# A change to a kernel

A Trainium2 kernel in raw Bass. Each change is traced through the code before it is run; then its result is given, and at the end why.

## The inputs

From the reference program:

~~~python
D_MODEL = 1024
BATCH = 1
SEQ = 256
DEPTH = 2
N_MEM = 256
EPS = 1e-6
DA_HEADS = 8
DA_HEAD_DIM = 64
DA_V_DIM = 2 * DA_HEAD_DIM
DA_WIDTH = DA_HEADS * DA_V_DIM
DA_QK_COLS = DA_HEADS * 2 * DA_HEAD_DIM
DA_LAMBDA_STD = 0.1
Q_BLOCK = 128
SSM_EXPAND = 2
SSM_INNER = SSM_EXPAND * D_MODEL
SSM_HEAD_DIM = 64
SSM_HEADS = SSM_INNER // SSM_HEAD_DIM
SSM_GROUPS = 4
SSM_STATE = 128
SSM_CONV = 5
SSM_CHUNK = 128
SSM_BC_COLS = SSM_GROUPS * SSM_STATE
SSM_CONV_CH = SSM_INNER + 2 * SSM_BC_COLS
SSM_DT_COLS = 2 * SSM_HEADS
DT_MIN = 0.001
DT_MAX = 0.1
XA_HEADS = 4
XA_HEAD_DIM = D_MODEL // XA_HEADS
XA_WIDTH = XA_HEADS * XA_HEAD_DIM
N_BRANCH = 3
GATE_COLS = N_BRANCH * D_MODEL
IN_SIZES = (DA_QK_COLS, DA_QK_COLS, DA_WIDTH, SSM_INNER, SSM_CONV_CH, SSM_DT_COLS, XA_WIDTH, GATE_COLS)
IN_COLS = sum(IN_SIZES)
BRANCH_IN = DA_WIDTH + SSM_INNER + XA_WIDTH
FFN_HIDDEN = -(-8 * D_MODEL // (3 * 256)) * 256
kernel_name = "hybrid_diffattn_bimamba2_memxattn_encoder"
~~~

The reference program's inputs, by name, type and shape:

~~~text
x: float32 [1, 256, 1024]
mem: float32 [1, 256, 1024]
mix_norm_g: float32 [2, 1024]
w_in: float32 [2, 1024, 12352]
da_lambda_q1: float32 [2, 64]
da_lambda_k1: float32 [2, 64]
da_lambda_q2: float32 [2, 64]
da_lambda_k2: float32 [2, 64]
da_subln_g: float32 [2, 128]
ssm_conv_w: float32 [2, 5, 3072]
ssm_conv_b: float32 [2, 3072]
ssm_dt_bias: float32 [2, 2, 32]
ssm_A_log: float32 [2, 2, 32]
ssm_D: float32 [2, 32]
ssm_norm_g: float32 [2, 2048]
mem_norm_g: float32 [2, 1024]
w_mem_kv: float32 [2, 1024, 2048]
w_branch: float32 [2, 4096, 1024]
w_out: float32 [2, 1024, 1024]
ffn_norm_g: float32 [2, 1024]
w_ffn_in: float32 [2, 1024, 5632]
w_ffn_out: float32 [2, 2816, 1024]
final_norm_g: float32 [1024]
~~~

## The kernel

This version passes the check below. Parts that the changes do not touch are left out, as marked.

~~~python
import math
from contextlib import ExitStack
import concourse.bass as bass
from concourse import mybir
F32 = mybir.dt.float32
F32R = mybir.dt.float32r
BF16 = mybir.dt.bfloat16
U32 = mybir.dt.uint32
ACT = mybir.ActivationFunctionType
ALU = mybir.AluOpType
AX = mybir.AxisListType
P = 128
D = 1024
T = 256
NT = T // P
KT = D // P
# ... lines 17 to 25 left out
FFN = 2816
FT = FFN // P
# ... lines 28 to 34 left out
RING = 4
LOOKAHEAD = 3
UT = 2
UC = 512
# ... lines 39 to 42 left out
def layer_groups():
# ... lines 44 to 46 left out
    g += [("k", 1, 4, "T"), ("v", 1, 4, "N"), ("xbc", 2, 4, "T"), ("z", 3, 4, "N"), ("z", 0, 4, "N")]
    g += [("z", 1, 4, "N"), ("gate0", 0, 4, "N"), ("z", 2, 4, "N"), ("br0", 0, 4, "N"), ("xbc", 3, 4, "T")]
    g += [("gate0", 1, 4, "N"), ("br0", 1, 4, "N"), ("gate2", 0, 4, "N"), ("br2", 0, 4, "N"), ("gate2", 1, 4, "N")]
# ... lines 50 to 56 stand in the diff
FIRST_UNIT = [sum(x[2] for x in GROUPS[:i]) for i in range(len(GROUPS))]
UNITS = sum(x[2] for x in GROUPS)
NGROUPS = len(GROUPS)
UNIT_GROUP = [i for i, x in enumerate(GROUPS) for _ in range(x[2])]
assert UNITS % RING == 0 and NGROUPS % 2 == 0
GI = {(x[0], x[1]): i for i, x in enumerate(GROUPS)}
N_FFN = FT // 2
CONV_ORDER = (4, 5, 0, 1, 2, 3)
DA_BANK = (3, 3, 3, 3)
XS_BANK = (0, 1, 0, 1, 0, 0, 0, 0)
SSM_BANK = (0, 1, 0, 1, 0, 1, 2, 3)
def layer_plan():
    plan = {engine: {} for engine in ("sp", "pe", "act", "dve", "pool")}
    def put(u, engine, kind, i=0):
        plan[engine].setdefault(u, []).append((kind, i))
    def first(kind, b):
        return FIRST_UNIT[GI[kind, b]]
    late = {("q", 0): 1, ("z", 0): 2, ("k", 1): 1, ("z", 2): 1, ("v", 0): 2, ("xbc", 1): 1, ("z", 3): 2}
    for g, (kind, b, units, _) in enumerate(GROUPS):
        if kind == "mk":
            put(FIRST_UNIT[g] + units + 1, "dve", "mk", g)
        if kind in ("mv", "xq", "q", "k", "v", "xbc", "z", "gate0", "gate1", "gate2"):
# ... lines 79 to 188 left out
    u = first("ffn", 0)
    put(u, "pe", "ffn_turn", 1)
    put(u, "act", "ffn_high", 1)
    put(u, "dve", "ffn_low", 1)
    put(u + 1, "dve", "ffn_sum")
# ... lines 194 to 199 stand in the diff
    put(u + 7, "dve", "mem_rstd")
    for b in range(4):
        put(u + 9 + 2 * b, "pe", "mem_turn", b)
        put(u + 10 + 2 * b, "act", "mem_high", b)
        put(u + 10 + 2 * b, "dve", "mem_low", b)
    put(first("down", 1) + 9, "dve", "fin_bias")
    return plan
PLAN = layer_plan()
def pool_splits(u):
# ... lines 209 to 215 stand in the diff
          side_uses):
    ctx = ExitStack()
    with ctx:
        def sb(name, cols, dtype=F32):
            return ctx.enter_context(nc.sbuf_tensor(name, [P, cols], dtype))
# ... lines 221 to 227 stand in the diff
        with nc.sbuf_tensor("actLf", [P, 32 * T], F32) as actLf:
            pass
        actL_t = sb("actL", 32 * T, F32R)
        raw_t = sb("w_raw", RING * UT * UC)
        wH_t, wL_t = sb("wH", RING * UT * UC, F32R), sb("wL", RING * UT * UC, F32R)
        regA, regB, scr = sb("regA", 6144), sb("regB", 6144), sb("scr", 6400)
        dts = sb("dts", 5 * P)
        aH_t, aL_t = sb("aH", P, F32R), sb("aL", P, F32R)
# ... lines 236 to 238 left out
        ident = sb("ident", P)
        upR, loR, onesR = (sb(n, P, F32R) for n in ("upR", "loR", "onesR"))
        cs_rows = nc.dram_tensor("cs_rows", (NT, 2 * SH, P), F32, kind="Internal").ap()
        small = sb("small", 96)
        gmem = sb("gmem", 8 * DEPTH)
        junk = sb("junk", UC, BF16)
        slopes = sb("slopes", 2 * P, BF16)
# ... lines 246 to 252 stand in the diff
        wL = wL_t[:, :].rearrange("p (s k c) -> p s k c", s=RING, k=UT)
        DA_A, SSM_A, XA_A, MEM_A, MRG_A = 0, 8, 24, 24, 0
        mkT, mvN, xqT = v3(actHf[:, T * (SSM_A + 8):T * (SSM_A + 16)], KT), v3(regA[:, 2048:4096], NT), v3(regA[:, 4096:6144], KT)
# ... lines 256 to 264 left out
        rdiag, rstd = v3(regB[:, 2048:2304], NT), regB[:, 2304:2560]
# ... lines 266 to 277 left out
        cb = [scr[:, 2560:3072], scr[:, 3072:3584]]
        cbprod = v3(regA[:, 4096:5120], SG)
        csT = scr[:, 4624:4752]
        ytmp = scr[:, 0:512]
        xsd = [scr[:, 512:1024], scr[:, 1024:1536]]
        xw = [regA[:, 5632:6144], scr[:, 1536:2048]]
# ... lines 284 to 289 stand in the diff
        dt_e, dt_u, dt_x, dt_l, dt_c = (scr[:, P * i:P * (i + 1)] for i in range(5))
        dtT = scr[0:64, 640:896]
        ones = onesR[:, :].bitcast(F32)
# ... lines 293 to 302 left out
        rs = [small[:, 40 + 4 * i:44 + 4 * i] for i in range(2)]
        nl = [small[:, 48 + 2 * i:50 + 2 * i] for i in range(2)]
        ss, sr = small[:, 56:64], small[:, 64:72]
# ... lines 306 to 312 stand in the diff
        raw_in = [sem(f"raw_in{s}") for s in range(RING)]
        h_done = [sem(f"h_done{s}") for s in range(RING)]
        l_done = [sem(f"l_done{s}") for s in range(RING)]
        unit_used = [sem(f"unit_used{s}") for s in range(RING)]
        psum_free = [sem(f"psum_free{i}") for i in range(2)]
        side_free = [sem(f"side_free{i}") for i in range(4)]
        tri_ready, ident_ready, ones_ready = sem("tri_ready"), sem("ident_ready"), sem("ones_ready")
        par_turned, lam_sum, lam_exp = (sem(n) for n in ("par_turned", "lam_sum", "lam_exp"))
        mem_diag, mem_bcast, mem_turned, mem_h, mem_ready, mem_std = (sem(n) for n in (
            "mem_diag", "mem_bcast", "mem_turned", "mem_h", "mem_ready", "mem_std"))
        x_half = sem("x_half")
        sq_done, sum_done, std_done, hn_done, h_turned, hh_done, h_ready = (sem("norm_" + n) for n in (
            "sq", "sum", "std", "scaled", "turned", "h", "ready"))
        f_turned, f_high, f_ready, f_sq, f_sum, f_std, f_diag, f_row = (sem("ffn_" + n) for n in (
            "turned", "h", "ready", "sq", "sum", "std", "diag", "row"))
        sp_pace, pe_pace = sem("sp_pace"), sem("pe_pace")
        xa_sc, xa_max, xa_exp, xa_p, xa_turned, xa_copied, xa_pv, xa_h, xa_y = (sem("xa_" + n) for n in (
            "sc", "max", "exp", "p", "turned", "copied", "pv", "h", "y"))
        da_sc, da_max, da_exp, da_att, da_turned, da_copied, da_pv, da_sd, da_n, da_yt, da_h, da_y = (
            sem("da_" + n) for n in ("sc", "max", "exp", "att", "turned", "copied", "pv", "sd", "n",
                                     "yt", "h", "y"))
        conv_done, silu_done, xs_turned, xs_ready = (sem(n) for n in (
            "conv_done", "silu_done", "xs_turned", "xs_ready"))
        dt_copied, dt_turned, dt_abs, dt_exp, dt_u1, dt_ln, a_ready, cs_done, cs_sub, cs_exp, dt_ready = (sem(n) for n in (
            "dt_copied", "dt_turned", "dt_abs", "dt_exp", "dt_u1", "dt_ln", "a_ready", "cs_done", "cs_sub", "cs_exp", "dt_ready"))
        cb_done, cb_ready, diff_done, exp_done, m_done, diag_done = (sem("ssm_" + n) for n in (
            "cb", "cb_ready", "diff", "exp", "m", "diag"))
        rowf_in = [sem(f"rowf_in{b}") for b in range(len(RF))]
        rowb_in = [sem(f"rowb_in{b}") for b in range(len(RB))]
        cst_turned, cst_copied, cst_stored, log_done = (sem(n) for n in (
            "cst_turned", "cst_copied", "cst_stored", "dt_log"))
        base_ready, fwd_done = sem("dt_base"), sem("ssm_fwd")
        slope_ready = sem("slope_ready")
        prod_done, cbdiag_done, dgain_done = sem("cb_prod"), sem("cb_diag"), sem("d_gain")
        xw_done, off_done, xsd_done, y_done, sd_done, n_done, yt_done, gh_done, ssm_y = (
# ... lines 348 to 355 stand in the diff
        w_in_v = w_in.rearrange("l (k p) c -> l p k c", p=P)
        w_kv_v = w_mem_kv.rearrange("l (k p) c -> l p k c", p=P)
        w_br_v = w_branch.rearrange("l (k p) c -> l p k c", p=P)
# ... lines 359 to 361 left out
        def cols(view, lay, k, col, n=UC):
            return view[lay, :, k:k + UT, col:col + n]
        def unit_source(lay, g, c):
# ... lines 365 to 372 left out
            if kind in ("out", "outb"):
                return cols(w_out_v, lay, k + (4 if kind == "outb" else 0), UC * b)
            if kind.startswith("br"):
                first = {"br0": 0, "br1": 8, "br2": 24}[kind]
                return cols(w_br_v, lay, first + k, UC * b)
            col = {"xq": XQ0, "q": DA_Q, "k": DA_K, "v": DA_V, "xbc": XBC0, "z": Z0, "gate0": GATE0,
                   "gate1": GATE0 + D, "gate2": GATE0 + 2 * D}[kind]
# ... lines 380 to 385 stand in the diff
            return lay * (NGROUPS // 2) + g // 2 + 2
        def wait_full(eng, lay, g):
            u = FIRST_UNIT[g] + GROUPS[g][2] - 1
            eng.wait_ge(unit_used[u % RING], use(lay, u) + 2)
        def wait_evacuated(eng, lay, kind, b):
            g = GI[kind, b]
            eng.wait_ge(psum_free[g % 2], used_after(lay, g))
        def each_step(engine, unit_fn, evac_fn, step_fn):
            u = 0
            while u < UNITS:
                g = UNIT_GROUP[u]
                c = u - FIRST_UNIT[g]
                unit_fn(u, g, c)
                if c == GROUPS[g][2] - 1:
                    evac_fn(g)
                for step in PLAN[engine].get(u, []):
                    step_fn(*step)
                u += 1
# ... lines 404 to 409 left out
        def _(sp):
# ... lines 411 to 414 left out
            def load(lay, u):
# ... lines 416 to 422 left out
                sp.wait_ge(l_done[slot], n + 1)
                sp.sem_inc(sp_pace, 1)
                if kind == "ffn":
                    dst = raw[:, slot].rearrange("p k (s c) -> p k s c", s=2)
# ... lines 427 to 429 left out
                elif kind == "dt":
                    dst = raw[:, slot].rearrange("p k c -> p (k c)")[:, 0:256].rearrange("p (k c) -> p k c", k=4)
                    sp.dma_start(dst, w_in_v[lay, :, 4 * c:4 * c + 4, DT0:DT0 + 64]).then_inc(raw_in[slot], 32)
                else:
                    src = unit_source(lay + u // UNITS, g, c)
                    sp.dma_start(raw[:, slot], src).then_inc(raw_in[slot], 32)
# ... lines 436 to 446 left out
            for lay in range(DEPTH):
                def step(lay, kind, i):
                    if kind == "mem_load" and lay < DEPTH - 1:
                        sp.wait_ge(y_done, 8 * lay + 8)
                        sp.sem_inc(sp_pace, 1)
                        for part in range(2):
                            load_mem(part)
                    elif kind == "rows":
                        g, c, hf = tick(i)
                        if i == 0:
                            sp.wait_ge(cst_stored, 16 * lay + 16)
                            sp.wait_ge(xa_pv, XH * lay + XH)
                        elif i >= len(RF):
                            sp.wait_ge(diff_done, 16 * lay + i - len(RF) + 1)
                        if i == 1:
                            sp.sem_inc(sp_pace, 1)
                            sp.wait_ge(cbdiag_done, lay + 1)
                        elif i >= len(RB):
                            sp.wait_ge(diag_done, 16 * lay + i - len(RB) + 1)
                        sp.sem_inc(sp_pace, 1)
                        q = slice(HPG * g + 4 * hf, HPG * g + 4 * hf + 4)
                        sp.dma_start(RF[i % len(RF)], cs_rows[c, q, :].partition_broadcast(P)
                                     ).then_inc(rowf_in[i % len(RF)], 16)
                        q = slice(SH + HPG * g + 4 * hf, SH + HPG * g + 4 * hf + 4)
                        sp.dma_start(RB[i % len(RB)], cs_rows[c, q, :].partition_broadcast(P)
                                     ).then_inc(rowb_in[i % len(RB)], 16)
                each_step("sp", lambda u, g, c: load(lay, u + LOOKAHEAD), lambda g: None, lambda *s: step(lay, *s))
            sp.wait_ge(hid_ready, N_FFN * DEPTH)
# ... lines 475 to 479 left out
        def _(pe):
            side = [0, 0, 0, 0]
            def take(lay, bank):
                pe.wait_ge(side_free[bank], lay * side_uses[bank] + side[bank] + 1)
                side[bank] += 1
            def mm(o, l, r, first, last):
                return nc.tensor.matmul(o, l, r, start=first, stop=last, skip_group_check=True)
# ... lines 487 to 517 left out
            def wait_operand(lay, kind, b, c):
# ... lines 519 to 532 left out
                elif kind == "outb" and b == 0:
                    pe.wait_ge(mrg_ready, 4 * lay + c + 3)
                elif kind == "down" and b == 0:
                    pe.wait_ge(hid_ready, N_FFN * lay + c + 1)
# ... lines 537 to 542 stand in the diff
                wait_operand(lay, kind, b, c)
                pe.wait_ge(h_done[slot], use(lay, u) + 1)
                aH_, aL_, a0 = operand(kind)
                first_unit, last_unit = c == 0 and kind != "outb", c == units - 1 and kind != "out"
                if layout == "T":
                    for m in range(4):
                        for kk in range(UT):
                            k = a0 + UT * c + kk
                            w_h = wH[:, slot, kk, P * m:P * (m + 1)]
                            o = dst[:, T * m:T * (m + 1)]
                            new = first_unit and kk == 0
                            mm(o, w_h, aH_[:, k, :], new and m % 2 == 0, False)
                            mm(o, w_h, aL_[:, k, :], False, False)
                    pe.wait_ge(l_done[slot], use(lay, u) + 2)
                    for m in range(4):
# ... lines 558 to 563 stand in the diff
                    for t in range(NT):
                        for kk in range(UT):
                            k = a0 + UT * c + kk
                            a_h, a_l = aH_[:, k, P * t:P * (t + 1)], aL_[:, k, P * t:P * (t + 1)]
                            o = dst[:, UC * t:UC * (t + 1)]
                            mm(o, a_h, wH[:, slot, kk, :], False, False)
                            mm(o, a_l, wH[:, slot, kk, :], False, False)
# ... lines 571 to 573 left out
                elif layout == "N":
# ... lines 575 to 582 left out
                    pe.wait_ge(l_done[slot], use(lay, u) + 2)
# ... lines 584 to 588 left out
                else:
# ... lines 590 to 592 left out
                    pe.wait_ge(l_done[slot], use(lay, u) + 2)
# ... lines 594 to 600 left out
            def step(lay, kind, i):
# ... lines 602 to 613 left out
                elif kind == "mrg_turn":
                    pe.wait_ge(mrg_sum, 2 * lay + i + 1)
                    for b in range(2 * i, 2 * i + 2):
                        take(lay, b)
                        turn(S[b], lambda t, k: mrg[:, t, P * (2 * b + k):P * (2 * b + k + 1)]).then_inc(mrg_turned, 1)
                elif kind == "ffn_turn":
                    pe.wait_ge(x_half, 4 * lay + 3 + i)
                    for b in range(2 * i, 2 * i + 2):
# ... lines 622 to 631 stand in the diff
                        mem_turn(lay, i)
                elif kind == "mem_row":
                    take(lay, 0)
                    pe.wait_ge(mem_diag, lay + 1)
                    for t in range(NT):
                        ins = mm(S[0][:, P * t:P * (t + 1)], ones, mdiag[:, t, :], True, True)
# ... lines 638 to 698 left out
                elif kind == "da_out":
                    bank = DA_BANK[i]
# ... lines 701 to 707 left out
                elif kind == "xs_turn":
                    bank = XS_BANK[i]
# ... lines 710 to 716 left out
                elif kind == "dt_turn":
                    take(lay, 1)
                    pe.wait_ge(dt_copied, lay + 1)
                    pe.sem_inc(pe_pace, 1)
# ... lines 721 to 724 left out
                elif kind == "dt_sums":
# ... lines 726 to 734 left out
                    mm(S[0][:, P:2 * P], onesR[:, :], aL_t[:, :], False, True).then_inc(cs_done, 1)
# ... lines 736 to 754 left out
                elif kind == "off":
# ... lines 756 to 759 left out
                    mm(S[3][:, :], cb[i // 2 % 2][:, P * (2 - c):P * (3 - c)], xw[i % 2], True, True).then_inc(off_done, 1)
                elif kind == "diag":
                    g, c, hf = tick(i)
                    bank = 1 + i // 2 % 2
# ... lines 764 to 772 left out
                elif kind == "ssm_turn":
                    g, c = i // 2, i % 2
                    bank = SSM_BANK[i]
# ... lines 776 to 787 left out
        def _(act):
# ... lines 789 to 791 left out
            for v in (conv_b, mix_norm_g, ffn_norm_g, ssm_norm_g):
                src = v.rearrange("l (c q) -> (l c) q", q=P)
                act.dma_start(prm[at:at + src.shape[0], 2, :], src).then_inc(par_in, 16)
                at += src.shape[0]
            act.dma_start(prm[112:114, 2, :], subln_g).then_inc(par_in, 16)
            for s in range(RING):
                act.sem_inc(unit_used[s], 1)
            act.sem_inc(x_half, 2)
# ... lines 800 to 813 left out
            def evac(lay, g):
                kind, b = GROUPS[g][:2]
                pair = g % 2
                src = PS[pair]
                if kind in ("xq", "q", "k"):
                    wait_full(act, lay, g)
                    dst = xqT[:, 4 * b:4 * b + 4, :] if kind == "xq" else (qT if kind == "q" else kT)[b]
                    nc.scalar.copy(dst, v3(src[:, :], 4)).then_inc(psum_free[pair], 1)
                elif kind == "v":
                    wait_full(act, lay, g)
                    nc.scalar.copy(vN[b], v3(src[:, :], NT)).then_inc(psum_free[pair], 1)
                elif kind == "mv":
                    act.wait_ge(mem_diag, lay + 1)
                    wait_full(act, lay, g)
                    for t in range(NT):
                        ins = nc.scalar.activation(mvN[:, t, UC * b:UC * (b + 1)], src[:, UC * t:UC * (t + 1)], ACT.Copy,
                                                   scale=mr[:, t:t + 1])
                    ins.then_inc(psum_free[pair], 1)
                elif kind == "xbc":
                    wait_full(act, lay, g)
                    n = CONV_ORDER.index(b)
                    if n > 0:
                        act.wait_ge(conv_done, 6 * lay + n)
                    nc.scalar.copy(cin[:, :, 2:2 + T], v3(src[:, :], 4))
                    for j in range(4):
                        t = 4 * b + j
                        q = CONV_T * 2 + t
                        ins = nc.scalar.activation(conv_tile(n)[:, j, :], src[:, T * j:T * (j + 1)], ACT.Identity,
                                                   bias=p_cb[:, t:t + 1], scale=p_cw[:, q:q + 1])
                    ins.then_inc(psum_free[pair], 1)
                elif kind == "z":
                    act.wait_ge(da_pv, HEADS * lay + HALF) if b < 2 else act.wait_ge(da_sc, HEADS * lay + HEADS)
                    wait_full(act, lay, g)
                    nc.scalar.activation(zN[:, :, UC * b:UC * (b + 1)], v3(src[:, :], NT),
                                         ACT.Silu).then_inc(psum_free[pair], 1)
                elif kind.startswith("gate"):
                    wait_full(act, lay, g)
                    before = sum(x[0].startswith("br") for x in GROUPS[:g])
                    if before and kind + str(b) != "gate11":
# ... lines 853 to 864 stand in the diff
                nc.scalar.activation(mtmp[:, D * t:D * (t + 1)], memN[:, t, :], ACT.Square,
                                     accum_out=ms[:, t:t + 1])
# ... lines 867 to 888 left out
            def step(lay, kind, i):
                if kind == "evac":
                    evac(lay, i)
                elif kind == "norm_square":
                    act.wait_ge(x_in, 16)
                    for h in range(2):
                        act.wait_ge(x_half, 4 * lay + 1 + h)
# ... lines 896 to 911 left out
                        high_turned(b, p_ffn).then_inc(f_high, 1)
                    square_half(i).then_inc(f_sq, 1)
# ... lines 914 to 919 stand in the diff
                            mem_square(lay, t)
                        mem_root()
# ... lines 922 to 924 left out
                elif kind == "xa_exp":
# ... lines 926 to 934 left out
                    ins.then_inc(side_free[b], 1)
                    act.drain().then_inc(xa_exp, 1)
                elif kind == "xa_copy":
                    act.wait_ge(xa_turned, XH * lay + i + 1)
                    nc.scalar.copy(attT, v3(S[2][:, :], 2)).then_inc(side_free[2], 1)
                    act.drain().then_inc(xa_copied, 1)
                elif kind == "xa_high":
                    act.wait_ge(xa_pv, XH * lay + i + 1)
                    nc.scalar.copy(actH[:, XA_A + 2 * i:XA_A + 2 * i + 2, :], v3(S[3][:, :], 2)).then_inc(xa_h, 1)
                elif kind == "da_exp":
# ... lines 945 to 950 left out
                    for q in range(4):
# ... lines 952 to 955 left out
                        if q % 2 == 1:
                            ins.then_inc(side_free[q // 2], 1)
# ... lines 958 to 960 left out
                elif kind == "da_copy":
                    act.wait_ge(da_turned, HEADS * lay + i + 1)
                    nc.scalar.copy(attT, v3(S[2][:, :], 2)).then_inc(side_free[2], 1)
                    act.drain().then_inc(da_copied, 1)
                elif kind == "da_head":
# ... lines 966 to 970 left out
                    ins.then_inc(side_free[2], 1)
# ... lines 972 to 987 left out
                elif kind == "xs_copy":
                    b, t = i // 2, i % 2
                    act.wait_ge(xs_turned, 8 * lay + i + 1)
                    bank = XS_BANK[i]
                    nc.scalar.copy(xsN[b][:, t, :], S[bank][:, :]).then_inc(side_free[bank], 1)
                    act.drain().then_inc(xs_ready, 1)
                elif kind == "dt_copy":
                    g = GI["dt", 0]
                    wait_full(act, lay, g)
                    nc.scalar.copy(dtT, PS[g % 2][0:64, 0:T]).then_inc(psum_free[g % 2], 1)
# ... lines 998 to 1009 left out
                elif kind == "cs_store":
                    act.wait_ge(cst_turned, lay + 1)
                    nc.scalar.copy(csT, S[1][:, 0:P]).then_inc(side_free[1], 1)
# ... lines 1013 to 1015 left out
                elif kind == "cb_rows":
# ... lines 1017 to 1020 left out
                    nc.scalar.copy(cb[i % 2], S[0][:, :]).then_inc(side_free[0], 1)
# ... lines 1022 to 1060 left out
            act.dma_start(xN, x.rearrange("b (t p) d -> p (b t) d", p=P)).then_inc(x_in, 16)
            act.wait_ge(row_in, 16 * ROW_LOADS)
            nc.scalar.activation(rows3[:, :, 64:128], rows3[:, :, 64:128], ACT.Exp)
            act.wait_ge(lam_sum, 1)
            nc.scalar.activation(lam4, lam4, ACT.Exp)
            act.drain().then_inc(lam_exp, 1)
# ... lines 1067 to 1077 stand in the diff
            act.wait_ge(fin_bias, 1)
            for t in range(NT):
                act.wait_ge(fin_x, t + 1)
                nc.scalar.activation(squares[2 + t], xN[:, t, UC:2 * UC], ACT.Square, accum_out=xss[:, 2 + t:3 + t])
# ... lines 1082 to 1085 left out
            nc.scalar.activation(fin[:, 1, 0:UC], fin[:, 1, 0:UC], ACT.Copy, scale=xr[:, 1:2]).then_inc(fin_first, 1)
# ... lines 1087 to 1090 left out
        def _(pool):
# ... lines 1092 to 1108 left out
            def split_l(lay, u):
# ... lines 1110 to 1115 left out
                nc.gpsimd.tensor_tensor(wL[:, slot].rearrange("p k c -> p (k c)")[:, q],
                                        raw[:, slot].rearrange("p k c -> p (k c)")[:, q],
                                        wH[:, slot].rearrange("p k c -> p (k c)")[:, q].bitcast(F32),
                                        ALU.subtract).then_inc(l_done[slot], 1)
            def step(lay, kind, i):
                g, c = i // 2, i % 2
                if kind == "weigh":
                    pool.wait_ge(xs_ready, 8 * lay + 2 * g + 2)
                    if i == 0:
                        pool.wait_ge(dt_ready, lay + 1)
                    elif i == 1:
                        pool.wait_ge(da_turned, HEADS * lay + HEADS)
                    else:
                        pool.wait_ge(off_done, 8 * lay + i - 1)
                    q = 64 * (1 - c) + SH * (1 - c) + HPG * g
                    nc.gpsimd.tensor_tensor(v3(xw[i % 2], HPG), v3(xsN[g][:, 1 - c, :], HPG),
                                            wgt[:, q:q + HPG].unsqueeze(2).broadcast_to([P, HPG, DH]),
                                            ALU.mult).then_inc(xw_done, 1)
                elif kind == "skip":
                    if i == 0:
                        pool.wait_ge(dgain_done, lay + 1)
                        pool.wait_ge(da_turned, HEADS * lay + HEADS - 1)
                    elif i == 1:
                        pool.wait_ge(da_turned, HEADS * lay + HEADS)
                    else:
                        pool.wait_ge(y_done, 8 * lay + i - 1)
                    nc.gpsimd.tensor_tensor(v3(xsd[i % 2], HPG), v3(xsN[g][:, c, :], HPG),
                                            dgain[:, SH * c + HPG * g:SH * c + HPG * (g + 1)].unsqueeze(2)
                                            .broadcast_to([P, HPG, DH]),
                                            ALU.mult).then_inc(xsd_done, 1)
            for u in range(LOOKAHEAD):
                split_l(0, u)
            for lay in range(DEPTH):
                def group_end(g):
                    kind, b = GROUPS[g][:2]
                    if kind == "br2":
                        pool.wait_ge(br_done, 2 * lay + b + 1)
                        q = mrg[:, :, UC * b:UC * (b + 1)]
                        nc.gpsimd.tensor_tensor(q, q, v3(sg, NT), ALU.add)
                        pool.drain().then_inc(sg_used, 1)
                each_step("pool", lambda u, g, c: split_l(lay, u + LOOKAHEAD), group_end, lambda *s: step(lay, *s))
        @block.vector
        def _(dve):
            v = nc.vector
            for s in range(RING):
                dve.sem_inc(l_done[s], 1)
            for i in range(4):
                dve.sem_inc(side_free[i], 1)
            dve.sem_inc(psum_free[0], 1)
            def split_l(lay, u):
# ... lines 1166 to 1171 left out
                v.tensor_tensor(wL[:, slot].rearrange("p k c -> p (k c)")[:, q],
                                raw[:, slot].rearrange("p k c -> p (k c)")[:, q],
                                wH[:, slot].rearrange("p k c -> p (k c)")[:, q].bitcast(F32),
                                ALU.subtract).then_inc(l_done[slot], 1)
            def low(out_l, full, high, scale=None):
                if scale is None:
                    return v.tensor_tensor(out_l, full, high.bitcast(F32), ALU.subtract)
                return v.scalar_tensor_tensor(out_l, full, scale, high.bitcast(F32), ALU.mult, ALU.subtract)
            def gains(g, n, width):
                return g.unsqueeze(2).broadcast_to([P, n, width])
            def params(lay):
                if lay == 0:
                    dve.wait_ge(par_turned, 1)
                    v.tensor_copy(v3(par[:, 0:256], 2)[:, :, 0:120], v3(S[1][:, 0:256], 2)[:, :, 0:120])
                    v.tensor_copy(par[:, 256:370], S[1][:, 256:370]).then_inc(side_free[1], 1)
# ... lines 1187 to 1206 left out
            def mem_split(n, b, g):
# ... lines 1208 to 1212 left out
                ins.then_inc(side_free[b], 1)
                dve.drain().then_inc(mem_ready, 1)
            def evac(lay, g):
                kind, b = GROUPS[g][:2]
                pair = g % 2
                src = PS[pair]
                cols = slice(UC * b, UC * (b + 1))
                if kind.startswith("br"):
                    gate = GI["gate" + kind[2], b]
                    sig = sg1[b] if kind == "br1" else sg
                    dve.wait_ge(psum_free[gate % 2], used_after(lay, gate))
                    wait_full(dve, lay, g)
                    if kind == "br0":
                        v.scalar_tensor_tensor(mrg[:, :, cols], v3(sg, NT), 1.0, v3(src[:, :], NT), ALU.add,
                                               ALU.mult)
                        dve.drain().then_inc(psum_free[pair], 1)
                        dve.drain().then_inc(sg_used, 1)
                    else:
                        v.scalar_tensor_tensor(v3(sig, NT), v3(sig, NT), 1.0, v3(src[:, :], NT), ALU.add, ALU.mult
                                               ).then_inc(psum_free[pair], 1)
                        if kind == "br2":
                            dve.drain().then_inc(br_done, 1)
                        else:
                            dve.drain()
                            v.tensor_tensor(mrg[:, :, cols], mrg[:, :, cols], v3(sig, NT), ALU.add)
                            dve.drain().then_inc(sg_used, 1)
                            dve.drain().then_inc(mrg_sum, 1)
                elif kind == "out":
                    dve.sem_inc(psum_free[pair], 1)
                elif kind == "down" and b == 1 and lay == DEPTH - 1:
                    for t in range(NT):
                        if t == 0:
# ... lines 1245 to 1273 stand in the diff
            def low_turned(b, gain, ready):
                for k in range(2):
                    q = 2 * b + k
                    ins = low(hL[:, q, :], S[b][:, T * k:T * (k + 1)], hH[:, q, :], gain[:, q:q + 1])
                ins.then_inc(side_free[b], 1)
                dve.drain().then_inc(ready, 1)
            def step(lay, kind, i):
# ... lines 1281 to 1295 left out
                elif kind == "mrg_low":
                    for b in range(2 * i, 2 * i + 2):
                        q = slice(MRG_A + 2 * b, MRG_A + 2 * b + 2)
                        dve.wait_ge(mrg_h, 4 * lay + b + 1)
                        low(actL[:, q, :], v3(S[b][:, :], 2), actH[:, q, :], 0.5).then_inc(side_free[b], 1)
# ... lines 1301 to 1308 left out
                elif kind == "ffn_diag":
# ... lines 1310 to 1312 left out
                    for t in range(NT):
                        v.tensor_scalar(rdiag[:, t, :], ident[:, :], xr[:, t:t + 1], None, ALU.mult)
                    dve.drain().then_inc(f_diag, 1)
                elif kind == "mem_rstd":
                    if lay < DEPTH - 1:
                        mem_rstd(lay)
# ... lines 1319 to 1324 stand in the diff
                    dve.drain().then_inc(fin_bias, 1)
                    dve.wait_ge(fin_in, 16)
                    v.tensor_tensor(fin[:, :, 0:UC], xN[:, :, 0:UC], gB[:, 0:UC].unsqueeze(1).broadcast_to([P, NT, UC]),
                                    ALU.mult)
                elif kind == "mem_row":
                    dve.wait_ge(mem_bcast, lay + 1)
                    v.tensor_copy(mrow, S[0][:, 0:T]).then_inc(side_free[0], 1)
                    dve.drain()
                elif kind == "mk":
                    b = GROUPS[i][1]
                    wait_full(dve, lay, i)
                    v.tensor_tensor(mkT[:, 4 * b:4 * b + 4, :], v3(PS[i % 2][:, :], 4),
                                    mrow.unsqueeze(1).broadcast_to([P, 4, T]), ALU.mult).then_inc(psum_free[i % 2], 1)
                elif kind == "xa_max":
# ... lines 1339 to 1342 left out
                    v.tensor_scalar(nmx[b][:, 0:2], mx[b][:, 0:2], -1.0 / 16.0, None, ALU.mult).then_inc(xa_max, 1)
# ... lines 1344 to 1352 left out
                elif kind == "xa_low":
                    dve.wait_ge(xa_h, XH * lay + i + 1)
                    q = slice(XA_A + 2 * i, XA_A + 2 * i + 2)
                    low(actL[:, q, :], v3(S[3][:, :], 2), actH[:, q, :]).then_inc(side_free[3], 1)
                    dve.drain().then_inc(xa_y, 1)
                elif kind == "da_max":
# ... lines 1359 to 1363 left out
                    v.tensor_scalar(nmx[b], mx[b], -0.125, None, ALU.mult).then_inc(da_max, 1)
# ... lines 1365 to 1381 left out
                elif kind == "da_low":
                    dve.wait_ge(da_h, 4 * lay + i + 1)
                    q = slice(DA_A + 2 * i, DA_A + 2 * i + 2)
                    bank = DA_BANK[i]
                    low(actL[:, q, :], v3(S[bank][:, :], 2), actH[:, q, :], p_sub).then_inc(side_free[bank], 1)
# ... lines 1387 to 1401 left out
                elif kind == "dt_in":
                    dve.wait_ge(dt_turned, lay + 1)
                    bias = r_dtb.unsqueeze(1).broadcast_to([P, NT, 64])
                    v.tensor_tensor(v3(dt_x, NT), v3(S[1][:, 0:P], NT), bias, ALU.add).then_inc(side_free[1], 1)
# ... lines 1406 to 1417 left out
                elif kind == "dt_out":
# ... lines 1419 to 1428 left out
                    low(aL_t[:, :], aN, aH_t[:, :]).then_inc(a_ready, 1)
                elif kind == "dt_cs":
# ... lines 1431 to 1435 left out
                    v.tensor_tensor(wgt, S[0][:, P:2 * P], cs, ALU.subtract).then_inc(side_free[0], 1)
# ... lines 1437 to 1445 left out
                elif kind == "cb_prod":
                    dve.wait_ge(silu_done, 6 * lay + 2)
                    dve.wait_ge(xa_pv, XH * lay + XH)
                    v.tensor_tensor(cbprod, BT, CT, ALU.mult).then_inc(prod_done, 1)
                elif kind == "d_gain":
# ... lines 1451 to 1455 left out
                    ins.then_inc(side_free[3], 1)
                    dve.drain()
                    v.tensor_tensor(v3(dgain, NT), v3(dgain, NT), r_D.unsqueeze(1).broadcast_to([P, NT, SH]),
                                    ALU.add).then_inc(dgain_done, 1)
# ... lines 1460 to 1479 left out
                elif kind == "join":
# ... lines 1481 to 1485 left out
                    dve.drain().then_inc(side_free[3], 1)
                    dve.wait_ge(diag_done, 16 * lay + 2 * i + 2)
                    bank = 1 + i % 2
                    v.tensor_tensor(ytmp, ytmp, S[bank][:, :], ALU.add)
                    dve.drain().then_inc(side_free[bank], 1)
# ... lines 1491 to 1509 left out
                elif kind == "ssm_low":
                    g, c = i // 2, i % 2
                    bank = SSM_BANK[i]
# ... lines 1513 to 1518 left out
                    ins.then_inc(side_free[bank], 1)
# ... lines 1520 to 1529 left out
            dve.drain().then_inc(psum_free[1], 1)
            dve.sem_inc(gain_ready, 1)
# ... lines 1532 to 1548 left out
            for lay in range(DEPTH):
                v.tensor_scalar(nlam2[:, lay:lay + 1], nlam2[:, lay:lay + 1], -lambda_init(lay), None, ALU.add)
            dve.drain()
            for lay in range(DEPTH):
# ... lines 1553 to 1567 stand in the diff
                v.reciprocal(xr[:, t:t + 1], xsum[:, t:t + 1])
                dve.drain().then_inc(fin_rstd, 1)
                done = slice(0, D) if t == 0 else slice(UC, D)
                v.tensor_scalar(fin[:, t, done], fin[:, t, done], xr[:, t:t + 1], None, ALU.mult).then_inc(fin_second, 1)
# ... lines 1572 to 1589 left out
~~~

## The check

Each version is built for the chip and then run in the instruction-level simulator with its race detector on. The run must end, and the outputs must be finite and agree with the reference within bounds. A version can fail by a data race, a semaphore race, a deadlock, NaN or inf, wrong values, a read of memory that it has not written, or a refusal by the build. The simulator fills memory that was never written with NaN and refuses most reads of bytes that still belong to an earlier tile.

## Change 1, to the kernel above

~~~diff
--- before.py
+++ after.py
@@ -50,7 +50,7 @@
     g += [("br2", 1, 4, "N")]
     g += [("gate1", nb, 4, "N") for nb in range(2)] + [("br1", nb, 8, "N") for nb in range(2)]
     g += [("out", nb, 2, "N") for nb in range(2)] + [("outb", nb, 2, "N") for nb in range(2)]
-    g += [("ffn", b, 4, "T") for b in range(FT // 2)]
+    g += [("ffn", b, 4, "T" if b == 0 else "C") for b in range(FT // 2)]
     g += [("down", nb, FT // UT, "N") for nb in range(2)]
     return g
 GROUPS = layer_groups()
@@ -194,6 +194,15 @@
     put(u + 2, "act", "ffn_root")
     put(u + 2, "dve", "ffn_diag")
     put(u + 3, "pe", "ffn_row")
+    for b in range(N_FFN):
+        u = first("ffn", b) + 4
+        if b:
+            put(u, "act", "hid_corr", b)
+        put(u, "dve", "hid_sum", b)
+        put(u + 1, "act", "hid_silu", b)
+        put(u + 2, "dve", "hid_mult", b)
+        put(u + 3, "act", "hid_high", b)
+        put(u + 3, "dve", "hid_low", b)
     u = first("down", 0)
     put(u, "sp", "mem_load")
     put(u + 6, "act", "mem_stats")
@@ -209,7 +218,7 @@
     u %= UNITS
     mixing = FIRST_UNIT[GI["xbc", 5]] <= u < FIRST_UNIT[GI["gate1", 1]]
     return u % 2 == 1 and u >= 2 * RING and not mixing
-SIDE_USES = [30, 26, 29, 22]
+SIDE_USES = [30, 27, 31, 23]
 PAR_LOADS, ROW_LOADS = 6, 7
 def build(nc, x, mem, mix_norm_g, w_in, lq1, lk1, lq2, lk2, subln_g, conv_w, conv_b, dt_bias, A_log, D_skip,
           ssm_norm_g, mem_norm_g, w_mem_kv, w_branch, w_out, ffn_norm_g, w_ffn_in, w_ffn_out, final_norm_g, out,
@@ -221,7 +230,7 @@
         def sem(name):
             return ctx.enter_context(nc.semaphore(name))
         xN_t = sb("xN", NT * D)
-        hH_t, hL_t = sb("hH", KT * T, F32R), sb("hL", KT * T, F32R)
+        hHL_t = sb("hHL", KT * 2 * T, F32R)
         with nc.sbuf_tensor("actHf", [P, 32 * T], F32) as actHf:
             pass
         actH_t = sb("actH", 32 * T, F32R)
@@ -246,7 +255,8 @@
         def v3(ap, n):
             return ap.rearrange("p (a b) -> p a b", a=n)
         xN = v3(xN_t[:, :], NT)
-        hH, hL = v3(hH_t[:, :], KT), v3(hL_t[:, :], KT)
+        hHL = hHL_t[:, :].rearrange("p (k s t) -> p k s t", k=KT, s=2)
+        hH, hL = hHL[:, :, 0, :], hHL[:, :, 1, :]
         actH, actL = v3(actH_t[:, :], 32), v3(actL_t[:, :], 32)
         raw = raw_t[:, :].rearrange("p (s k c) -> p s k c", s=RING, k=UT)
         wH = wH_t[:, :].rearrange("p (s k c) -> p s k c", s=RING, k=UT)
@@ -284,6 +294,7 @@
         sg = scr[:, 5120:6144]
         sg1 = [sg, scr[:, 0:1024]]
         hid = scr[:, 0:512]
+        gate, gate_corr, up_corr = sg[:, 0:512], sg[:, 512:1024], scr[:, 512:1024]
         gB = scr[:, 1024:2048]
         dtv, aN, cs, eo, wgt = (dts[:, P * i:P * (i + 1)] for i in range(5))
         lnd, dgain = aN, aN[:, 0:NT * SH]
@@ -306,7 +317,8 @@
         s4, r4 = small[:, 72:76], small[:, 76:80]
         xsum, xr, xss = small[:, 80:82], small[:, 82:84], small[:, 84:88]
         PS = [ctx.enter_context(nc.psum_tensor(f"PS{i}", [P, 1024], F32)) for i in range(2)]
-        S = [ctx.enter_context(nc.psum_tensor(f"S{i}", [P, 512], F32)) for i in range(4)]
+        SS = ctx.enter_context(nc.psum_tensor("S", [P, 2048], F32))
+        S = [SS[:, 512 * i:512 * (i + 1)] for i in range(4)]
         par_in, row_in, x_in, stored = (sem(n) for n in ("par_in", "row_in", "x_in", "stored"))
         mem_in = [sem(f"mem_in{part}") for part in range(2)]
         gain_in, gain_turned, gain_ready = (sem("mem_gain_" + n) for n in ("in", "turned", "ready"))
@@ -348,8 +360,8 @@
             sem("ssm_" + n) for n in ("xw", "off", "xsd", "y", "sd", "n", "yt", "gh", "out"))
         sg_used, br_done = sem("sg_used"), sem("br_done")
         mrg_sum, mrg_turned, mrg_h, mrg_ready = (sem("mrg_" + n) for n in ("sum", "turned", "h", "ready"))
-        gate_scaled, gate_done, up_done, hid_h, hid_ready = (sem(n) for n in (
-            "gate_scaled", "gate_done", "up_done", "hid_h", "hid_ready"))
+        corr_out, gate_scaled, gate_done, hid_done, hid_h, hid_ready = (sem(n) for n in (
+            "corr_out", "gate_scaled", "gate_done", "hid_done", "hid_h", "hid_ready"))
         down_half = sem("down_half")
         fin_in, fin_sq, fin_bias, fin_x, fin_std, fin_rstd, fin_first, fin_second = (sem("fin_" + n) for n in (
             "in", "sq", "bias", "x", "std", "rstd", "first", "second"))
@@ -380,6 +392,8 @@
             return cols(w_in_v, lay, k, col + UC * b)
         def use(lay, u):
             return lay * (UNITS // RING) + u // RING
+        def halves(ap):
+            return ap.rearrange("p (m s t) -> p m s t", m=2, s=2)
         def past_end(lay, u):
             return lay == DEPTH - 1 and u >= UNITS
         def used_after(lay, g):
@@ -537,6 +551,9 @@
             def unit(lay, u, g, c):
                 kind, b, units, layout = GROUPS[g]
                 slot, pair = u % RING, g % 2
+                if kind == "ffn" and b in (1, 2) and c == 0:
+                    for bank in (2 * pair, 2 * pair + 1):
+                        take(lay, bank)
                 dst = PS[pair]
                 if c == 0 and kind != "outb":
                     pe.wait_ge(psum_free[pair], lay * (NGROUPS // 2) + g // 2 + 1)
@@ -558,6 +575,17 @@
                         for kk in range(UT):
                             w_l = wL[:, slot, kk, P * m:P * (m + 1)]
                             ins = mm(dst[:, T * m:T * (m + 1)], w_l, aH_[:, a0 + UT * c + kk, :], False,
+                                     last_unit and kk == UT - 1)
+                elif layout == "C":
+                    banks = [dst[:, 0:512], dst[:, 512:1024], S[2 * pair], S[2 * pair + 1]]
+                    for m in range(4):
+                        for kk in range(UT):
+                            mm(v3(banks[m], 2), wH[:, slot, kk, P * m:P * (m + 1)], hHL[:, UT * c + kk, :, :],
+                               first_unit and kk == 0, False)
+                    pe.wait_ge(l_done[slot], use(lay, u) + 2)
+                    for m in range(4):
+                        for kk in range(UT):
+                            ins = mm(banks[m][:, 0:T], wL[:, slot, kk, P * m:P * (m + 1)], hH[:, UT * c + kk, :], False,
                                      last_unit and kk == UT - 1)
                 elif kind == "down" and b == 1 and last_unit and lay == DEPTH - 1:
                     pe.wait_ge(l_done[slot], use(lay, u) + 2)
@@ -622,10 +650,10 @@
                         take(lay, b)
                         turn(S[b], lambda t, k: xN[:, t, P * (2 * b + k):P * (2 * b + k + 1)]).then_inc(f_turned, 1)
                 elif kind == "ffn_row":
-                    take(lay, 0)
+                    take(lay, 2)
                     pe.wait_ge(f_diag, lay + 1)
                     for t in range(NT):
-                        ins = mm(S[0][:, P * t:P * (t + 1)], ones, rdiag[:, t, :], True, True)
+                        ins = mm(S[2][:, P * t:P * (t + 1)], ones, rdiag[:, t, :], True, True)
                     ins.then_inc(f_row, 1)
                 elif kind == "mem_turn":
                     if lay < DEPTH - 1:
@@ -853,12 +881,6 @@
                         act.wait_ge(sg_used, 6 * lay + before)
                     tile = sg1[b] if kind == "gate1" else sg
                     nc.scalar.activation(tile, src[:, :], ACT.Tanh, scale=0.5).then_inc(psum_free[pair], 1)
-            def hidden(lay, g, tile):
-                n = N_FFN * lay + (g - GI["ffn", 0])
-                act.wait_ge(gate_scaled, n + 1)
-                nc.scalar.activation(sg[:, 0:512], sg[:, 0:512], ACT.Silu).then_inc(gate_done, 1)
-                act.wait_ge(up_done, n + 1)
-                nc.scalar.copy(actH_t[:, tile], hid).then_inc(hid_h, 1)
             def mem_square(n, t):
                 for part in range(2):
                     act.wait_ge(mem_in[part], 16 if n is None else 16 * (n + 2))
@@ -914,6 +936,19 @@
                 elif kind == "ffn_root":
                     act.wait_ge(f_sum, lay + 1)
                     nc.scalar.activation(xsum, xsum, ACT.Sqrt, bias=eps, scale=1.0 / D).then_inc(f_std, 1)
+                elif kind == "hid_corr":
+                    g = GI["ffn", i]
+                    pair = g % 2
+                    wait_full(act, lay, g)
+                    nc.scalar.copy(v3(gate_corr, 2), halves(PS[pair][:, :])[:, :, 1, :])
+                    nc.scalar.copy(v3(up_corr, 2), halves(SS[:, 1024 * pair:1024 * (pair + 1)])[:, :, 1, :]
+                                   ).then_inc(corr_out, 1)
+                elif kind == "hid_silu":
+                    act.wait_ge(gate_scaled, N_FFN * lay + i + 1)
+                    nc.scalar.activation(gate, gate, ACT.Silu).then_inc(gate_done, 1)
+                elif kind == "hid_high":
+                    act.wait_ge(hid_done, N_FFN * lay + i + 1)
+                    nc.scalar.copy(actH_t[:, 2 * i * T:(2 * i + 2) * T], hid).then_inc(hid_h, 1)
                 elif kind == "mem_stats":
                     if lay < DEPTH - 1:
                         for t in range(NT):
@@ -1067,11 +1102,7 @@
             for lay in range(DEPTH):
                 def unit(u, g, c):
                     split_h(lay, u + LOOKAHEAD)
-                def group_end(g):
-                    kind, b = GROUPS[g][:2]
-                    if kind == "ffn":
-                        hidden(lay, g, slice(2 * b * T, (2 * b + 2) * T))
-                each_step("act", unit, group_end, lambda *s: step(lay, *s))
+                each_step("act", unit, lambda g: None, lambda *s: step(lay, *s))
             nc.scalar.activation(xsum[:, 0:1], eps, ACT.Sqrt)
             act.wait_ge(x_half, 4 * DEPTH + 1)
             square_half(0).then_inc(fin_sq, 1)
@@ -1245,29 +1276,22 @@
                             dve.wait_ge(down_half, 1)
                         else:
                             wait_full(dve, lay, g)
-                        v.tensor_tensor(xN[:, t, cols], xN[:, t, cols], src[:, UC * t:UC * (t + 1)], ALU.add)
+                        v.scalar_tensor_tensor(xN[:, t, cols], src[:, UC * t:UC * (t + 1)], xr[:, t:t + 1], xN[:, t, cols],
+                                               ALU.mult, ALU.add)
                         dve.drain().then_inc(fin_x, 1)
                         v.tensor_tensor(fin[:, t, cols], xN[:, t, cols], gB[:, cols], ALU.mult)
-                elif kind in ("outb", "down"):
+                elif kind == "down":
+                    wait_full(dve, lay, g)
+                    for t in range(NT):
+                        ins = v.scalar_tensor_tensor(xN[:, t, cols], src[:, UC * t:UC * (t + 1)], xr[:, t:t + 1],
+                                                     xN[:, t, cols], ALU.mult, ALU.add)
+                    ins.then_inc(psum_free[pair], 1)
+                    dve.drain().then_inc(x_half, 1)
+                elif kind == "outb":
                     wait_full(dve, lay, g)
                     v.tensor_tensor(xN[:, :, cols], xN[:, :, cols], v3(src[:, :], NT), ALU.add
                                     ).then_inc(psum_free[pair], 1)
                     dve.drain().then_inc(x_half, 1)
-            def hidden(lay, g, tile):
-                pair = g % 2
-                n = N_FFN * lay + (g - GI["ffn", 0])
-                r2 = rstd.unsqueeze(1).broadcast_to([P, 2, T])
-                wait_full(dve, lay, g)
-                v.tensor_tensor(v3(sg[:, 0:512], 2), v3(PS[pair][:, 0:512], 2), r2, ALU.mult)
-                dve.drain().then_inc(gate_scaled, 1)
-                v.tensor_tensor(v3(hid, 2), v3(PS[pair][:, 512:1024], 2), r2, ALU.mult).then_inc(psum_free[pair], 1)
-                dve.drain()
-                dve.wait_ge(gate_done, n + 1)
-                v.tensor_tensor(hid, hid, sg[:, 0:512], ALU.mult)
-                dve.drain().then_inc(up_done, 1)
-                dve.wait_ge(hid_h, n + 1)
-                low(actL_t[:, tile], hid, actH_t[:, tile]).then_inc(hid_ready, 1)
-                dve.drain()
             def sum_halves(done):
                 v.tensor_tensor(xsum, xss[:, 0:2], xss[:, 2:4], ALU.add)
                 dve.drain().then_inc(done, 1)
@@ -1319,6 +1343,40 @@
                 elif kind == "mem_low":
                     if lay < DEPTH - 1:
                         mem_split(lay, i, gmem[:, 8 * (lay + 1):8 * (lay + 2)])
+                elif kind == "hid_sum":
+                    g = GI["ffn", i]
+                    pair = g % 2
+                    r2 = rstd.unsqueeze(1).broadcast_to([P, 2, T])
+                    if i == 0:
+                        dve.wait_ge(f_row, lay + 1)
+                        v.tensor_copy(rstd, S[2][:, 0:T]).then_inc(side_free[2], 1)
+                        dve.drain()
+                        wait_full(dve, lay, g)
+                        v.tensor_tensor(v3(gate, 2), v3(PS[pair][:, 0:512], 2), r2, ALU.mult)
+                        dve.drain().then_inc(gate_scaled, 1)
+                        v.tensor_copy(hid, PS[pair][:, 512:1024]).then_inc(psum_free[pair], 1)
+                        dve.drain()
+                    else:
+                        dve.wait_ge(corr_out, (N_FFN - 1) * lay + i)
+                        v.tensor_tensor(v3(gate, 2), halves(PS[pair][:, :])[:, :, 0, :], v3(gate_corr, 2), ALU.add)
+                        dve.drain()
+                        v.tensor_tensor(v3(gate, 2), v3(gate, 2), r2, ALU.mult)
+                        dve.drain().then_inc(gate_scaled, 1)
+                        v.tensor_tensor(v3(hid, 2), halves(SS[:, 1024 * pair:1024 * (pair + 1)])[:, :, 0, :],
+                                        v3(up_corr, 2), ALU.add).then_inc(psum_free[pair], 1)
+                        dve.drain()
+                        if i >= N_FFN - 2:
+                            for bank in (2 * pair, 2 * pair + 1):
+                                dve.sem_inc(side_free[bank], 1)
+                elif kind == "hid_mult":
+                    dve.wait_ge(gate_done, N_FFN * lay + i + 1)
+                    v.tensor_tensor(hid, hid, gate, ALU.mult)
+                    dve.drain().then_inc(hid_done, 1)
+                elif kind == "hid_low":
+                    tile = slice(2 * i * T, (2 * i + 2) * T)
+                    dve.wait_ge(hid_h, N_FFN * lay + i + 1)
+                    low(actL_t[:, tile], hid, actH_t[:, tile]).then_inc(hid_ready, 1)
+                    dve.drain()
                 elif kind == "fin_bias" and lay == DEPTH - 1:
                     dve.wait_ge(fin_sq, 1)
                     v.tensor_scalar(s4[:, 0:2], xss[:, 0:2], 1.0 / D, EPS, ALU.mult, ALU.add)
@@ -1553,15 +1611,7 @@
                 def unit(u, g, c):
                     split_l(lay, u + LOOKAHEAD)
                 def group_end(g):
-                    kind, b = GROUPS[g][:2]
-                    if kind == "ffn":
-                        if b == 0:
-                            dve.wait_ge(f_row, lay + 1)
-                            v.tensor_copy(rstd, S[0][:, 0:T]).then_inc(side_free[0], 1)
-                            dve.drain()
-                        hidden(lay, g, slice(2 * b * T, (2 * b + 2) * T))
-                    else:
-                        evac(lay, g)
+                    evac(lay, g)
                 each_step("dve", unit, group_end, lambda *s: step(lay, *s))
             for t in range(NT):
                 dve.wait_ge(fin_std, t + 1)
~~~

### Trace

1. Hunks in order.
 - ffn groups 1 to 10 get layout "C".
 - The plan gains hid_corr, hid_sum, hid_silu, hid_mult, hid_high and hid_low.
 - SIDE_USES goes from [30, 26, 29, 22] to [30, 27, 31, 23].
 - hH and hL become interleaved views of hHL.
 - gate, gate_corr and up_corr name parts of scr.
 - S becomes four slices of one PSUM tensor SS.
 - up_done goes; corr_out and hid_done arrive.
 - `halves` is added.
 - PE takes side banks at ffn 1 and 2 and gains the C branch.
 - ffn_row moves from S[0] to S[2].
 - ACT and DVE lose `hidden` and gain steps.
 - The down evacuation multiplies by xr.
 - DVE group_end calls only evac.

2. Space. hHL has 8*2*256 = 4096 columns, as hH and hL had together. PSUM is 2*1024 + 2048 fp32 columns = 16 KiB, all eight banks. SS starts after two 4 KiB tensors, so each S[i] is one 2 KiB bank. No growth.

3. C matmul shapes. The moving operand `hHL[:, UT * c + kk, :, :]` is [128, 2, 256], contiguous, 512 columns; the output `v3(banks[m], 2)` is one whole bank. Each m has its own bank, so `first_unit and kk == 0` clears the bits of that bank only. The correction `banks[m][:, 0:T]` adds wL times hH on bits already set. Each bank then holds wH·hH + wL·hH in its first half and wH·hL in its second, the three terms of layout T. m = 0, 1 (gate) lie in PS[pair], and m = 2, 3 (up) in S[2*pair] and S[2*pair+1]. `SS[:, 1024 * pair:1024 * (pair + 1)]` is exactly those two, and `halves` picks s = 0 or 1 with m step 512. Values match.

4. Is a factor lost? The old hid was up·r·silu(gate·r), with r2 on both halves. The new hid omits r on up, for i = 0 (`v.tensor_copy(hid, PS[pair][:, 512:1024])`) and for i > 0. Down is linear, and r depends on the token alone. In the down output tokens are on partitions, and the evacuation multiplies tile t by `xr[:, t:t+1]`. ffn_diag builds rdiag from the same xr, and rstd is its broadcast. The factor returns in the down branch and in the final b == 1 branch.

5. Does xr still hold that value? The printed later write is `v.reciprocal(xr[:, t:t+1], ...)` after each_step, so after both t trips of the final evacuation on the same engine. fin_bias writes s4; ACT's early Sqrt writes xsum. mem_rstd's body is left out, but the memory norm has its own ms and mr. The next layer's norm waits on x_half, which follows the down read. Closed on the printed lines.

6. Side counts. Bank 0 loses ffn_row and gains a take: 30. Bank 1 gains one: 27. Bank 2 gains the row and a take: 31. Bank 3 gains one: 23. Consecutive groups 1 and 2 have opposite pairs, so each bank is taken once. Releases come at i = 9 and 10, again one of each pair. For each bank, one take meets one release. Rstd's copy releases bank 2 for ffn_row.

7. Can the takes deadlock? With u the first unit of ffn 0, PE runs ffn_row after unit u+3, and ffn 1 starts at u+4. If its pair is 1 it needs bank 2 freed by DVE's hid_sum 0 at step u+4. Before that, DVE's split_l for u+6 needs unit u+2 used, which PE has passed. No cycle. Banks from ffn_turn are released by ffn_low beforehand. The next side user, mem_turn, starts at down 0 + 9, after the releases at ffn 9 + 4 and down 0 + 0.

8. Reuse of S banks by ffn 3 to 10 without a take. PE waits psum_free[pair], incremented by the hid add, the last DVE read of SS. DVE got there through corr_out, attached to ACT's second copy; ACT is strict FIFO, so both of its reads are over. For i = 1 corr_out must be 10*lay + 1, for i = 10 it is 10*lay + 10: ten increments per layer. Bank collisions: ACT reads, then DVE reads, then PE writes, all chained; meanwhile PE works on the other pair. Closed.

9. The pipeline by steps, f = first unit of ffn i. f+4: ACT corr, DVE sum. f+5: ACT silu after gate_scaled. f+6: DVE mult after gate_done. f+7: ACT high after hid_done, DVE low after hid_h. f+8 is the next corr and sum. Each wait is on an earlier step or the same step of the other engine, never crosswise. Splits for unit f+7 are issued at step f+4 before the plan steps, so PE can proceed. For i = 10 the steps are down 0 + 0 to + 3.

10. Down 0, unit c, waits hid_ready 11*lay + c + 1. c = 10 needs the low at DVE step down 0 + 3, whose split of unit down 0 + 6 needs only down 0 + 2 used. That PE unit wants hid_ready 3, long since met. No hang.

11. Overwrites. Can ACT's corr i overwrite gate_corr or up_corr that DVE still reads for i-1? ACT passed hid_high i-1, which waited hid_done after a DVE drain, later than both reads. hid: DVE's next write follows hid_low, which waited hid_h. gate: DVE's mult is drained before the next sum, and ACT's silu finished by gate_done. The first up_corr write, scr[512:1024], overlaps sg1[1]; its br1 reader precedes mrg_sum and the outb evacuation, behind x_half, which PE waits on in ffn_turn before the f_turned that ACT waits for.

12. Is the late rstd read safe against SP's mem_load at down 0? That load's own wait is y_done only, and SP's earlier l_done waits do not reach the reads in ffn 10, so it was already unordered with the old reads there; rstd is regB[:, 2304:2560].

13. Operand rules. Each DVE add has one PSUM input, which the Trainium skill's PSUM page requires; the second is gate_corr or up_corr in SBUF. scalar_tensor_tensor has src in PSUM, xr and xN in SBUF. ACT writes SBUF fp32. Same-engine read-after-write: gate add, drain, multiply; hid, drain, mult; rstd copy, drain. All separated.

14. Removed code. DVE's evac on an ffn group matches no branch and does nothing; psum_free is incremented once per ffn group by hid_sum. up_done has no printed waiter left. x_half still gets one increment per down group except the final one. PE at ffn 1 issues two takes plus the psum_free and h_done waits in a row; each is its own wait, and the Trainium skill does not say that such a run is limited.

15. Weighing. No printed line breaks ordering, count or value. The riskiest new access is ACT's read of S[2*pair] banks beside DVE and PE, closed by `dve.wait_ge(corr_out, (N_FFN - 1) * lay + i)` and the psum_free increment on the up add. The moved factor xr is second, closed by step 5. What remains is left-out lines using old names or overlapping regions. The forecast is a pass.

Verdict before the run: it passes the check (chance of passing: 85 in 100).

### Result

The version passed the check. It also gave the right result on a Trainium2 chip.

## Why change 1 passed

A near version failed with a data race:

~~~text
RaceCondition: Single-core race (core 0)
READ(scr) without proper synchronization with prior op WRITE(scr) which is DVE instruction #541, but this READ is only synchronized with DVE instructions through #540.
Prior Instruction I-15157 : DVE TensorCopy out=[dt.float32@scr_set:[[6400, 128], [1, 512]]] in=[dt.float32@PS1_set+512:[[1024, 128], [1, 512]]]  update:S[psum_free1]++1
Current Instruction I-15161 : DVE TensorTensor wait:S[gate_done]>=1 out=[dt.float32@scr_set:[[6400, 128], [1, 512]]] in=[dt.float32@scr_set:[[6400, 128], [1, 512]], dt.float32@scr_set+5120:[[6400, 128], [1, 512]]] op=AluOpType.mult 
Prior Instruction Traceback:
  File
~~~

From that version to this one:

~~~diff
--- before.py
+++ after.py
@@ -1356,4 +1356,5 @@
                         dve.drain().then_inc(gate_scaled, 1)
                         v.tensor_copy(hid, PS[pair][:, 512:1024]).then_inc(psum_free[pair], 1)
+                        dve.drain()
                     else:
                         dve.wait_ge(corr_out, (N_FFN - 1) * lay + i)
@@ -1364,6 +1365,6 @@
                         v.tensor_tensor(v3(hid, 2), halves(SS[:, 1024 * pair:1024 * (pair + 1)])[:, :, 0, :],
                                         v3(up_corr, 2), ALU.add).then_inc(psum_free[pair], 1)
+                        dve.drain()
                         if i >= N_FFN - 2:
-                            dve.drain()
                             for bank in (2 * pair, 2 * pair + 1):
                                 dve.sem_inc(side_free[bank], 1)
~~~

The easiest place to break is `hid` on the Vector engine. `hid_sum` writes it, by `v.tensor_copy(hid, PS[pair][:, 512:1024])` for i = 0 or by the add with `up_corr` for i > 0. `hid_mult` then reads it. The wait that `hid_mult` makes before this read is `gate_done`; `split_l` calls also run between the two steps, and their waits are in left-out lines, but the message shows that nothing there covered the write. ACT gives that after `gate_scaled`, which sits on a drain issued before the `hid` write, so `gate_done` says nothing about that write. The `dve.drain()` after each write closes the gap.

The near version lacked it for i = 0. Its message names that pair: TensorCopy I-15157 writes scr columns 0 to 511, and TensorTensor I-15161, waiting `gate_done>=1`, reads them while synchronized only through #540, one short of #541. For i = 1 to 8 the add was also undrained, the same gap; the run stopped earlier, so that is not run. For i = 9 and 10 a drain stood inside the `if`.

The deciding rule is in the message and the Vector engine page: program order does not make a same-engine read-after-write safe. The PSUM page says a drain instruction waits until the engine is idle. This version also passed on the chip; the near version was not run there.

The trace in hindsight. The forecast was right. Step 13 decided it: "hid, drain, mult" is exactly the pair that the near version left open. Step 8 holds on recount: corr_out rises by ten per layer. Step 6 holds too: the side takes come to 30, 27, 31 and 23. The pass gives no sign of trouble in the doubts that rested on left-out lines: other writers of `xr` (step 5), release by ffn_low (step 7), the place of `mtmp` (step 11), the place of `memN` (step 12) and waiters on `up_done` (step 14). Those lines themselves stay unseen.

To carry over. When a fused Vector sequence is split into steps, check each same-engine write and later read for a drain or wait issued after that write; a semaphore that another engine returns covers only what preceded its own trigger.
